# A change to a kernel

A Trainium2 kernel in raw Bass. Each change is traced through the code before it is run; then its result is given, and at the end why.

## The inputs

From the reference program:

~~~python
D_MODEL = 1024
BATCH = 1
SEQ = 256
DEPTH = 1
MOBA_HEADS = 8
HEAD_DIM = 64
MOBA_WIDTH = MOBA_HEADS * HEAD_DIM
MOBA_BLOCK = 256
MOBA_TOPK = 3
MOBA_Q_CHUNK = 32
ROPE_THETA = 500000.0
ROPE_DIM = HEAD_DIM // 4
RWKV_HEADS = 8
RWKV_WIDTH = RWKV_HEADS * HEAD_DIM
RWKV_DECAY_LORA = 64
RWKV_AAA_LORA = 64
RWKV_GATE_LORA = 128
RWKV_SHIFT_WIDTH = 3 * RWKV_WIDTH + RWKV_DECAY_LORA + RWKV_AAA_LORA + RWKV_GATE_LORA
GN_EPS = 64e-5
IN_SIZES = (MOBA_WIDTH, MOBA_WIDTH, MOBA_WIDTH, RWKV_SHIFT_WIDTH, 2 * D_MODEL)
IN_WIDTH = sum(IN_SIZES)
PEER_HEADS = 8
PEER_NKEYS = 128
PEER_EXPERTS = PEER_NKEYS * PEER_NKEYS
PEER_QDIM = 256
PEER_HALF = PEER_QDIM // 2
PEER_TOPK = 16
PEER_CHUNK = 128
RMS_EPS = 1e-6
NEG_INF = -1e30
DEPTH_2 = 2
N_A = DEPTH_2 // 2
N_B = DEPTH_2 - N_A
H_A = 4
DK_A = D_MODEL // H_A
DV_A = 2 * DK_A
WIDTH_A = H_A * DV_A
CHUNK = 128
ROPE_BASE_A = 10000.0
H_B = 16
QK_NOPE = 128
QK_ROPE = 64
V_HEAD = 128
Q_LORA = 768
KV_LORA = 512
Q_BLOCK = 128
def setup_inputs(seed=0):
    out = dict(first_inputs(seed))
    for name, value in second_inputs(seed + 1).items():
        if name != "x":
            out[name + "_2"] = value
    return out
def setup_inputs(seed=0):
    import zlib
    import numpy as np
    out = dict(_drawn_inputs(seed))
    spreads = {}
    factors = {'b_ada': 3.608,
     'norm1_g': 5.059,
     'q_norm_g': 8.0,
     'k_norm_g': 8.0,
     'rwkv_w2': 6.539,
     'rwkv_k_k': 7.695,
     'rwkv_k_a': 4.041,
     'rwkv_ln_g': 8.0,
     'rwkv_ln_b': 32.715,
     'norm2_g': 3.908,
     'b_q_norm_2': 8.0,
     'kv_norm_2': 8.0}
    for name, (base, spread) in spreads.items():
        noise = np.random.default_rng([zlib.crc32(name.encode()), seed]).standard_normal(out[name].shape)
        drawn = base * np.exp(spread * noise) if base else spread * noise
        out[name] = __import__('jax').numpy.asarray(drawn.astype(out[name].dtype))
    for name, factor in factors.items():
        out[name] = (out[name] * factor).astype(out[name].dtype)
    return out
~~~

## The kernel

This version passes the check below. Parts that the changes do not touch are left out, as marked.

~~~python
import concourse.bass as bass
from concourse import mybir
from concourse.alu_op_type import AluOpType as ALU
from contextlib import ExitStack
import numpy as np
F32 = mybir.dt.float32
F32R = mybir.dt.float32r
I32 = mybir.dt.int32
U32 = mybir.dt.uint32
ACT = mybir.ActivationFunctionType
AX = mybir.AxisListType
P = 128
T = 256
# ... lines 14 to 47 left out
BASE = MANY * PIECE
PEER_BASE = FEW * PIECE
ARENA = 36200
# ... lines 51 to 65 left out
    for _ in range(4):
# ... lines 67 to 87 left out
CHUNKS = chunk_order()
LATER = CHUNKS.index(("a_qk", 0))
def chunk_size(c):
    kt, nf, _ = WEIGHTS[CHUNKS[c][0]]
# ... lines 92 to 101 left out
        elif c in mixed:
# ... lines 103 to 111 left out
def chunk_rounds():
    n, rounds = [0] * MANY, []
    for c in range(len(CHUNKS)):
# ... lines 115 to 122 left out
def dma_order():
    lo, hi = CHUNKS.index(("in_v", 0)), CHUNKS.index(("adr", 15)) + 1
    def free(c):
        return chunk_before(c) + (0.5 if CHUNKS[c][0] == "adr" else -1.5)
    return list(range(lo)) + sorted(range(lo, hi), key=free) + list(range(hi, len(CHUNKS)))
# ... lines 128 to 135 left out
        self.at, self.bank, self.zero, self.dry = {}, {}, zero, True
    def on(self, name):
        if self.dry:
            return self.at.get(name, (self.zero, 1))
        return self.at[name]
class Lane:
    def __init__(self, q, sem, marks):
        self.q, self.sem, self.marks, self.n, self.met = q, sem, marks, 0, {}
    def wait_ge(self, sem, v):
        if v > self.met.get(sem.name, 0):
            self.met[sem.name] = v
            self.q.wait_ge(sem, v)
    def up(self, name=None):
        self.n += 1
        if name is not None:
            self.mark(name)
        return self.sem, 1
    def mark(self, name):
        self.marks.at[name] = (self.sem, self.n)
    def last(self):
        return self.sem, self.n
class Arena:
    def __init__(self, t, lo, hi):
        self.t, self.at, self.hi = t, lo, hi
    def take(self, n):
        o = self.at
        self.at += n
        assert self.at <= self.hi, (self.at, self.hi)
        return self.t[:, o:o + n]
# ... lines 165 to 168 left out
def bc(ap, n):
    return ap.unsqueeze(1).broadcast_to([P, n, T])
# ... lines 171 to 176 left out
class Mem:
    def __init__(self, nc, ctx, D, out):
        def sbuf(name, shape, dt=F32):
            return ctx.enter_context(nc.sbuf_tensor(name, shape, dt))
        def sem(name):
            return ctx.enter_context(nc.semaphore(name))
        self.D, self.out = D, out
        self.ar, self.con, self.vec = sbuf("ar", [P, ARENA]), sbuf("con", [P, C1W]), sbuf("vec", [P, VECW])
# ... lines 185 to 187 left out
        self.RL = sbuf("RL", [P, 16 * T], F32R)[:, :].rearrange("p (k t) -> p k t", k=16)
        self.WH, self.WL = sbuf("WH", [P, NS * PIECE], F32R), sbuf("WL", [P, NS * PIECE], F32R)
        self.ps = [ctx.enter_context(nc.psum_tensor(f"ps{i}", [P, 512], F32)) for i in range(8)]
        self.pe_done, self.dve_done, self.act_done, self.pool_done = (
# ... lines 192 to 197 stand in the diff
        self.peer()
        self.layer_a()
        self.layer_b()
    def cst(self, name, lo=0, hi=None):
        o, w = C1[name]
        return self.con[:, o + lo:o + (w if hi is None else hi)]
    def vc(self, name, i=0, n=1):
        o, _ = VEC[name]
        return self.vec[:, o + i:o + i + n]
    def m4(self, name):
        return self.cst(name).unsqueeze(1).broadcast_to([P, 4, P])
    def tile(self, name):
        return self.ps[self.marks.bank.get(name, 0)][:, :]
    def chunk(self, c):
        s = chunk_slot(c)
        o = s * PIECE if c >= LATER or s < FEW else self.extra_at + (s - FEW) * PIECE
        return self.ar[:, o:o + chunk_size(c)]
    def loaded(self, c):
        return self.slot_loaded[chunk_slot(c)], 16 * ROUND[c]
    def front(self):
        ar = self.ar
        A = Arena(ar, FEW * PIECE, ARENA)
        self.cA, self.sA, self.tS = A.take(T), A.take(T), A.take(256).rearrange("p (q i) -> p q i", q=4)
        self.cwide = ar[:, A.at:A.at + 1024]
# ... lines 222 to 229 left out
        self.XN = ar[:, xn_at:xn_at + 2048].rearrange("p (k t) -> p k t", k=8)
        self.XM = ar[:, xn_at + 2048:xn_at + 4096].rearrange("p (k t) -> p k t", k=8)
# ... lines 232 to 238 left out
        R = Arena(ar, prep_at, A.at)
# ... lines 240 to 245 left out
        L = Arena(ar, lora_at, lora_at + 1536)
# ... lines 247 to 252 left out
        S = Arena(ar, places_at, A.at)
# ... lines 254 to 259 left out
        Q = Arena(ar, st_at, st_at + 2048)
# ... lines 261 to 263 left out
        self.sqH, self.rsH = ar[:, places_at:places_at + 2048].rearrange("p (k t) -> p k t", k=8), self.Ysq[:, 0, :]
        self.MIX = ar[:, prep_at:prep_at + 2048].rearrange("p (k t) -> p k t", k=8)
# ... lines 266 to 270 left out
    def peer(self):
        ar, RH, RL = self.ar, self.RH, self.RL
        third = 32 * T
        self.H = ar[:, PEER_BASE:PEER_BASE + 3 * third].rearrange("p (i t) -> p i t", t=T)
        at = PEER_BASE + 2 * third
        self.Qp = Arena(ar, at, ARENA).tiles(16)
        self.S = ar[:, at + 4096:at + 8192].rearrange("p (a g n) -> p a g n", a=2, g=16)
        M = Arena(ar, at, at + 4096)
        self.cand = M.take(2048).rearrange("p (h x) -> p h x", h=8)
        self.top = M.take(256).rearrange("p (g k) -> p g k", g=16)
        self.ti = M.take(256).bitcast(U32).rearrange("p (g k) -> p g k", g=16)
        self.tif = M.take(256).rearrange("p (h a k) -> p h a k", h=8, a=2)
        self.bs = M.take(128).rearrange("p (h k) -> p h k", h=8)
        self.bj = M.take(128).bitcast(U32).rearrange("p (h k) -> p h k", h=8)
        self.raw, self.fi = M.take(128).bitcast(U32), M.take(128)
# ... lines 286 to 294 stand in the diff
        B = Arena(self.ar, BASE, ARENA)
        K2B = B.take(512)
        self.keep = B.at
        K2 = B.take(2048)
        self.K2, self.K2B = K2, K2B
        self.cosA, self.sinA, self.dec = K2[:, 0:T], K2[:, T:2 * T], K2[:, 512:2048]
        self.cosB, self.sinB = K2B[:, 0:T], K2B[:, T:2 * T]
        self.QK = B.tiles(16)
        self.V2 = B.take(4096).rearrange("p (t f) -> p t f", t=2)
        self.Gs = B.tiles(16)
        self.tb = [B.tiles(4) for _ in range(2)]
        self.sgA = [B.tiles(2) for _ in range(2)]
        self.PT = [B.take(384) for _ in range(4)]
        self.meanA, self.rsdA = B.take(T), B.take(T)
        self.diag = [B.take(128) for _ in range(8)]
# ... lines 310 to 312 left out
    def layer_b(self):
        B = Arena(self.ar, self.keep, ARENA)
        self.kr, self.Kn = B.tiles(2), B.tiles(16)
        self.V3 = B.take(4096).rearrange("p (t f) -> p t f", t=2)
        self.Qr = B.tiles(8)
        at = B.at
        self.Qn = B.tiles(16)
        Bn = Arena(self.ar, at, B.at)
        self.lat, self.Ql, self.sq6 = Bn.tiles(4), Bn.tiles(6), Bn.tiles(6)
        self.rsdB, self.meanB = B.take(T), B.take(T)
        self.sr = B.tiles(2)
        self.sgB = [B.tiles(2) for _ in range(2)]
        self.att3 = [B.take(384) for _ in range(3)], [B.take(384) for _ in range(2)]
        self.GB = B.tiles(16)
        self.lnB = flat(self.V3)[:, 0:2048].rearrange("p (k t) -> p k t", k=8)
class Feed:
    def __init__(self, split):
        self.split, self.issued, self.taken, self.ni, self.nt = split, 0, 0, 0, 0
    def take(self):
        while self.issued < len(CHUNKS) and self.ni - self.nt < NS and self.issued - self.taken < FEW:
            name, j = CHUNKS[self.issued]
            if name not in RAW:
                if self.split is not None:
                    self.split(self.ni, name, j)
                self.ni += 1
            self.issued += 1
        n = self.nt
        if CHUNKS[self.taken][0] not in RAW:
            self.nt += 1
        self.taken += 1
        return n
def low_on_gpsimd(name, j):
    return name == "in_g" or name == "u" and j < 32 and j % 4 != 3
def split_views(m, n, name, j):
    kt, nf, _ = WEIGHTS[name]
    c = CHUNKS.index((name, j))
# ... lines 349 to 355 left out
        kt, nf, _ = WEIGHTS[SPLIT[x][0]]
# ... lines 357 to 362 left out
        for _ in range(2 * nf - 1):
# ... lines 364 to 372 left out
        for _ in range(3):
# ... lines 374 to 387 left out
    for _ in range(n):
        next(steps, None)
def finish(steps):
    for _ in steps:
        pass
def beside(main, side, ratio):
    due = 0.0
    for _ in main:
        due += ratio
        while due >= 1:
            due -= 1
            next(side, None)
def tensor_program(q, m):
    p = Lane(q, m.pe_done, m.marks)
    on, cst, small = m.marks.on, m.cst, m.small
    ident, ones, blk = cst("ident"), cst("ones"), cst("blk")
    RH, RL = m.RH, m.RL
# ... lines 405 to 411 left out
        m.marks.bank[name] = b
        return m.ps[b][:, :]
    def bank(name, of=ring):
        b = of["ids"][of["at"] % len(of["ids"])]
        of["at"] = (of["at"] + 1) % len(of["ids"])
        return give(b, name)
    def mm(o, pairs, start=True, stop=True, skip=False):
        for i, (l, r) in enumerate(pairs):
            ins = q.matmul(o, l, r, start=start and i == 0, stop=stop and i == len(pairs) - 1, skip_group_check=skip)
        return ins
# ... lines 422 to 426 left out
    def take():
        n = feed.take()
        name, j = SPLIT[n]
        _, _, h, l, halves = split_views(m, n, name, j)
        return n, h, l, halves
# ... lines 432 to 480 left out
    def colsum(tile, x, nk, need):
        p.wait_ge(*on(need))
        mm(bank(tile)[:, 0:T], [(ones, x[:, k, :]) for k in range(nk)]).then_inc(*p.up(tile))
    def tile_sums(tag, f, last, sq, x=None):
# ... lines 485 to 490 left out
        ins = mm(b[:, T:2 * T], [(ones, sq[:, f, :])], start=f == 0 and x is None, stop=f == last, skip=True)
        if f == last:
            ins.then_inc(*p.up((tag, "sums")))
    def blksum(tag, src, need):
        s2 = flat(src)
        for f in range(2):
            b = bank((tag, f))
            p.wait_ge(*on(need))
            mm(b, [(blk, s2[:, f * 512:(f + 1) * 512])]).then_inc(*p.up((tag, f)))
# ... lines 500 to 504 left out
    def spread(tag, rows, need):
# ... lines 506 to 508 left out
        for g in range(2):
            if g == 1:
                p.wait_ge(*p.last())
            for f, o in zip(range(0, 4, 2), banks):
                s = slice(32 * (f + g), 32 * (f + g) + 32)
                mm(o[:, g * w:(g + 1) * w], [(cst("spread")[s, :], rows[s, :])]).then_inc(*p.up((tag, f)))
    def ada(j):
# ... lines 516 to 520 left out
        p.wait_ge(*m.loaded(c))
# ... lines 522 to 531 left out
    def attention(tag, heads, dv, parts, vof, base, pts, scs, need):
        def scores(h):
# ... lines 534 to 538 left out
            mm(b[:, 128:384], [(x[:, 128:256], k[:, 0:256]) for x, k in pr]).then_inc(*p.up((tag, "sc", h)))
# ... lines 540 to 545 left out
        def values(h):
# ... lines 547 to 550 left out
            mm(b[o:o + dv, 128:256], [(vof(h, 1), pts[h % 2][:, 256:384])], start=False).then_inc(*p.up((tag, "va", h)))
# ... lines 552 to 655 left out
    def states():
        ST, U, WT = m.ST, m.U0, m.WT
        beT, kdT, vT = (m.turned[n] for n in ("be", "kd", "v"))
        for c in range(8):
# ... lines 660 to 681 left out
            if c < 7:
                p.wait_ge(*on(("out", ("ws", c, 1))))
                outer(bs, beT, lambda par, k, f: U[rb:rb + 32, hf, par, k, :], False).then_inc(*p.up(("state mm", c)))
            if c % 4 == 3:
# ... lines 686 to 688 left out
                for g in gs:
                    p.wait_ge(*on(("out", ("ar", g))))
# ... lines 691 to 714 left out
    def partners(f):
# ... lines 716 to 719 left out
        mm(b, [(cst("rotA"), m.qk[:, f:f + 2, :])]).then_inc(*p.up(("rotA", f)))
    def y_sum(tag, hf, src, need):
        b = bank((tag, hf))
        p.wait_ge(*on(need))
        mm(b4(b), [(blk, src[:, :, hf * P:(hf + 1) * P])]).then_inc(*p.up((tag, hf)))
# ... lines 725 to 727 left out
    def front():
# ... lines 729 to 733 left out
        mm(bank(("norm1",))[:, 0:T], [(ones, m.rs)]).then_inc(*p.up(("norm1",)))
# ... lines 735 to 767 left out
        ring["ids"], ring["at"] = [0, 1, 2, 3, 4, 7], 0
# ... lines 769 to 779 left out
        at = attention("moba", 8, 64, lambda h: [(head(m.qk[:, 0:4, :], h), head(m.qk[:, 4:8, :], h))],
                       lambda h, kt: m.Vt[:, kt, 64 * h:64 * h + 64], lambda h: 64 * (h % 2), m.att1[1], m.att1[0],
                       ["qk ready"])
        for i, _ in enumerate(states()):
# ... lines 784 to 801 left out
        ring["ids"], ring["at"] = list(range(7)), 0
# ... lines 803 to 825 left out
        for _ in range(16):
# ... lines 827 to 829 left out
    def up(b_):
        for r in range(16):
            n, h, l, halves = take()
            tile = ("up", b_, r)
            b = bank(tile)
            for i, (x, z) in enumerate(halves):
                p.wait_ge(*on(("lo", n, i)))
                for e in range(2):
                    fs = slice(e * P, (e + 1) * P)
                    ins = mm3(b[:, e * T:(e + 1) * T], [(h[:, k, fs], l[:, k, fs], RH[:, k, :], RL[:, k, :])
                                                        for k in range(x, z)], start=i == 0 and e == 0,
                              stop=i == 1 and e == 1, skip=True)
                    if e == 0:
                        yield
# ... lines 844 to 858 stand in the diff
        for r in range(16):
            n, h, l, _ = take()
            p.wait_ge(*on(("hidden lo", b_, r)))
            xh, xl = m.HG[r % 2]
            end = b_ == 3 and r == 15
            for e, tt in ((0, 0), (1, 0), (0, 1), (1, 1)) if end else ((0, 0), (0, 1), (1, 0), (1, 1)):
                p.wait_ge(*on(("lo", n, e)))
                ts = slice(tt * P, (tt + 1) * P)
                for dh in range(2):
                    ds = slice(dh * 512, dh * 512 + 512)
                    ins = mm3(acc[tt * 2 + dh], [(xh[:, e, ts], xl[:, e, ts], h[:, e, ds], l[:, e, ds])],
                              start=b_ == 1 and r == 0 and e == 0, stop=end and e == 1)
                ins.then_inc(*p.up(("down", b_, r)))
                if end and e == 1:
                    p.mark(("down tokens", tt))
                if tt == 1:
                    p.mark(("used", n, e))
                yield
    def peer():
        proj("wq", 0, by="xs2")
        feed.take()
        p.wait_ge(*m.loaded(CHUNKS.index(("sub", 0))))
        p.wait_ge(*on(("out", ("wq", 14))))
        sub = m.chunk(CHUNKS.index(("sub", 0)))
        for tt in range(2):
            for g in range(0, 16, 4):
                tile = ("keys", tt, g)
                b = bank(tile)
                for k in range(4):
                    ins = mm(b[:, k * P:(k + 1) * P], [(m.Qp[:, g + k, tt * P:(tt + 1) * P], sub[:, (g + k) * P:(g + k + 1) * P])])
                ins.then_inc(*p.up(tile))
        p.mark("sub used")
        ring["ids"], ring["at"] = [0, 1, 2, 3], 0
        finish(up(0))
        finish(up(1))
        for tt in range(2):
            b = bank(("ids", tt))
            p.wait_ge(*on("routed"))
            for i in range(3):
                ins = q.transpose(b[:, i * P:(i + 1) * P], m.res[tt][i], ident)
# ... lines 899 to 912 stand in the diff
            holder[4 + i] = ("down", i)
        banks = [bank(("turn back", k)) for k in range(0, 8, 2)]
        for tt in range(2):
            p.wait_ge(*on(("out", ("down", 2 * tt))))
            p.wait_ge(*on(("out", ("down", 2 * tt + 1))))
# ... lines 918 to 922 left out
        ring["ids"], ring["at"] = list(range(7)), 0
# ... lines 924 to 932 left out
    def retention():
        proj("a_qk", 0, by="xs3")
        steps = tok_steps("a_v", 0)
        for h in range(4):
# ... lines 937 to 940 left out
            mm(b[:, 0:256], [(k[:, d, 0:128], x[:, d, :]) for d in range(2)])
            mm(b[:, 256:384], [(k[:, d, 128:256], x[:, d, 128:256]) for d in range(2)]).then_inc(*p.up(("ret", h)))
        finish(steps)
        steps = proj_steps("a_g", 0)
        for j in range(8):
            some(steps, 4)
            if j < 4:
# ... lines 948 to 950 left out
                for tt in range(2):
                    b = bank(("ret o", j, tt))
                    mm(b, [(w[:, tt * P:(tt + 1) * P], m.V2[:, 0, c])] + [(w[:, 256:384], m.V2[:, 1, c])] * tt
                       ).then_inc(*p.up(("ret o", j, tt)))
            elif j >= 5:
                for h in (0, 1) if j == 5 else (j - 4,):
                    for f in range(0, 4, 2):
# ... lines 958 to 960 left out
                        for g in range(2):
                            for tt in range(2):
                                o = g * T + tt * P
                                ins = mm(b[:, o:o + P], [(m.oT[h][:, tt, (f + g) * P:(f + g + 1) * P], m.diag[2 * h + tt])])
# ... lines 965 to 968 left out
    def rotB(tag, x, need):
# ... lines 970 to 972 left out
        mm(b[:, 0:n * T], [(cst("rotB"), x)]).then_inc(*p.up((tag, "rot")))
# ... lines 974 to 997 left out
        for _ in attention("mla", 16, 128, parts, lambda h, kt: m.V3[:, kt, h * P:(h + 1) * P], lambda h: 0, m.att3[1],
                           m.att3[0], ["qr roped"]):
# ... lines 1000 to 1008 left out
def scalar_program(q, m):
    a = Lane(q, m.act_done, m.marks)
    on, cst, vc, small, tile = m.marks.on, m.cst, m.vc, m.small, m.tile
    RH, RL = m.RH, m.RL
    def AC(o, x, f, name=None, apart=False, **k):
        if not apart:
            a.wait_ge(*a.last())
        q.activation(o, x, f, **k).then_inc(*a.up(name))
    def hi(n, name, j):
        c, src, h, l, halves = split_views(m, n, name, j)
        a.wait_ge(*m.loaded(c))
        for i, (x, z) in enumerate(halves):
            if n >= NS:
                a.wait_ge(*on(("used", n - NS, half_over(n, i))))
            q.activation(h[:, x:z, :], src[:, x:z, :], ACT.Copy).then_inc(*a.up(("hi", n, i)))
# ... lines 1024 to 1026 left out
    def copies(dst):
        def each(t, f, n):
            a.wait_ge(*on(t))
            q.activation(dst[:, f:f + n, :], tile(t)[:, 0:n * T].rearrange("p (n t) -> p n t", n=n),
                         ACT.Copy).then_inc(*a.up(("out", t)))
        return each
    def token_copies(dst):
        def each(t, tt, f, n):
            a.wait_ge(*on(t))
            q.activation(dst[:, tt, f:f + n], tile(t)[:, 0:n], ACT.Copy).then_inc(*a.up(("out", t)))
        return each
    def split_act(tag, src, k0, *need):
# ... lines 1039 to 1041 left out
        for x in range(0, nk, 4):
            z = min(x + 4, nk)
            q.activation(RH[:, k0 + x:k0 + z, :], src[:, x:z, :], ACT.Copy).then_inc(*a.up((tag, "hi", x)))
# ... lines 1045 to 1052 left out
        AC(o, x, ACT.Sqrt, name, scale=1.0 / n, bias=cst("eps", eps, eps + 1))
# ... lines 1054 to 1057 left out
    def ada_rows(j):
# ... lines 1059 to 1061 left out
        q.activation(m.ada_rows[j % 2], tile(("ada", j))[:, 0:256], ACT.Copy).then_inc(*a.up(("out", ("ada", j))))
# ... lines 1063 to 1093 left out
    def front():
# ... lines 1095 to 1114 left out
        for _ in range(7):
# ... lines 1116 to 1194 left out
        at = attention("moba", 8, evac, m.att1[1], m.att1[0])
# ... lines 1196 to 1215 left out
        for x in range(0, 8, 4):
            some(steps, 8)
            a.wait_ge(*on(("mix", x + 2)))
            q.activation(RH[:, x:x + 4, :], m.MIX[:, x:x + 4, :], ACT.Copy).then_inc(*a.up(("mixs", "hi", x)))
# ... lines 1220 to 1232 left out
    def turned(nm):
        for h in range(2):
            t = ("turned", nm, h)
            a.wait_ge(*on(t))
            AC(m.turned[nm][:, h, :], tile(t), ACT.Copy, ("out", t))
    def beside_recurrence():
        yield from walk_tok("in_v", feed, token_copies(m.Vt))
        def queries(t, f, n):
# ... lines 1241 to 1244 left out
            q.activation(m.qk[:, f:f + n, :], b, ACT.Copy, scale=vc("kg" if i else "qg")).then_inc(*a.up(("out", t)))
        yield
        qk = walk("in_qk", feed, queries)
        for nm in ("v", "al", "be", "kd"):
            if nm == "v":
                a.wait_ge(*on("bonus ready"))
# ... lines 1251 to 1256 left out
        def half_tanh(t, f, n):
            a.wait_ge(*on(t))
            a.wait_ge(*on(("yk", 3) if f < 4 else ("ar", 3) if f < 8 else ("wt", 3)))
# ... lines 1260 to 1263 left out
        for _ in range(16):
# ... lines 1265 to 1267 left out
    def group(g):
# ... lines 1269 to 1271 left out
        def copy(o, t, b):
            a.wait_ge(*on(t))
            q.activation(o, b, ACT.Copy).then_inc(*a.up(("out", t)))
# ... lines 1275 to 1297 left out
    def up(b_):
        for r in range(16):
            feed.take()
            yield
            yield
            yield
            t = ("up", b_, r)
            a.wait_ge(*on(t))
            if b_ == 3:
                a.wait_ge(*on("ids ready"))
            elif b_ == 2:
                a.wait_ge(*on(("hidden lo", 1, r)))
            i0 = 32 * PLACE[b_] + 2 * r
            q.activation(m.H[:, i0:i0 + 2, :], tile(t).rearrange("p (n t) -> p n t", n=2),
                         ACT.Gelu).then_inc(*a.up(("out", t)))
# ... lines 1313 to 1319 stand in the diff
                a.wait_ge(*on(("down", before, 14 + r)))
            i0 = 32 * PLACE[b_] + 2 * r
            q.activation(m.HG[r % 2][0], m.H[:, i0:i0 + 2, :], ACT.Copy).then_inc(*a.up(("hidden hi", b_, r)))
        pair(0)
        for r in range(16):
            feed.take()
            if r < 15:
                pair(r + 1)
# ... lines 1328 to 1333 stand in the diff
            for _ in range(4):
                yield
            for _ in range(2):
                yield
            gf = m.res[tt][2].rearrange("p (h k) -> p h k", h=8)
            a.wait_ge(*on(("best", tt)))
            AC(gf, gf, ACT.Exp, ("best exp", tt))
# ... lines 1341 to 1345 left out
    def peer():
        proj("wq", copies(m.Qp))
        feed.take()
        for tt in range(2):
            for g in range(0, 16, 4):
                t = ("keys", tt, g)
                a.wait_ge(*on(t))
                AC(m.S[:, tt, g:g + 4, :], b4(tile(t)), ACT.Copy, ("out", t))
        r = routing()
# ... lines 1355 to 1361 stand in the diff
        finish(down(2, 0))
        finish(down(3, 2))
        for tt in range(2):
            a.wait_ge(*on(("down tokens", tt)))
            AC(m.ot[:, tt, 512:1024], m.ps[4 + tt * 2 + 1][:, :], ACT.Copy, ("out", ("down", tt * 2 + 1)))
        for k in range(0, 8, 2):
            a.wait_ge(*on(("x peer", k + 1)))
            q.activation(RH[:, k:k + 2, :], m.X[:, k:k + 2, :], ACT.Copy).then_inc(*a.up(("xs3", "hi", k)))
        barrier(2)
    def retention():
        proj("a_qk")
        def values(t, tt, f, n):
            a.wait_ge(*on(t))
            i = 4 * (f // 512) + 2 * (f // 256 % 2) + tt
            q.activation(m.V2[:, tt, f:f + n], tile(t)[:, 0:n], ACT.Copy,
# ... lines 1377 to 1384 left out
        def heads_out(h):
            o = (8 + 4 * h) % 16
            a.wait_ge(*on(("o retention", h)))
            q.activation(RH[:, o:o + 4, :], m.oA[:, 4 * h:4 * h + 4, :], ACT.Copy).then_inc(*a.up(("os", "hi", h)))
        steps = walk("a_g", feed, silu)
        for j in range(8):
            some(steps, 4)
            if j < 4:
                for tt in range(2):
# ... lines 1394 to 1396 left out
                    AC(m.tb[tt][:, 0:2, :], pairs(tile(t)), ACT.Square, ("o squared", j), accum_out=m.o_squares[:, i:i + 1])
                    q.activation(m.oT[j][:, tt, :], tile(t), ACT.Copy).then_inc(*a.up(("out", t)))
            if j == 3:
                a.wait_ge(*a.last())
# ... lines 1401 to 1413 left out
    def layer_norm(l, sq, mean, rsd):
        tag = ("ln", l)
        AC(small[:, 48:49], cst("eps", 0, 1), ACT.Sqrt)
        a.wait_ge(*on((tag, "sums")))
        AC(mean, m.ps[7][:, 0:T], ACT.Square, (tag, "mean squared"), scale=1.0 / 1024)
        root(rsd, (tag, "var"), rsd, 1, 2, (tag, "root"))
    def mla():
        def with_squares(dst, tag, at, *need):
            def each(t, f, n):
# ... lines 1423 to 1427 left out
                q.activation(dst[:, g:g + 2, :], b, ACT.Copy).then_inc(*a.up(("out", t)))
            return each
        def sum_root(tag, n):
            root(m.rsdB, (tag, "ms"), tile((tag, "ms"))[:, 0:T], n, 0, (tag, "root"))
            a.mark(("out", (tag, "ms")))
        def gate(t, f, n):
            i = f // 2
            a.wait_ge(*on(t))
            if i >= 2:
                a.wait_ge(*on(("out", ("b_g", f - 4))))
            q.activation(m.sgB[i % 2], pairs(tile(t)), ACT.Tanh, scale=0.5).then_inc(*a.up(("tanh b", f)))
# ... lines 1439 to 1454 left out
        def heads_out(i):
            o = (8 + 2 * i) % 16
            a.wait_ge(*on(("o gated", i)))
            q.activation(RH[:, o:o + 2, :], m.Qn[:, 2 * i:2 * i + 2, :], ACT.Copy).then_inc(*a.up(("os2", "hi", i)))
        at = attention("mla", 16, lambda h, b, name: AC(m.Qn[:, h, :], b[:, 0:256], ACT.Copy, name), m.att3[1], m.att3[0])
        for i, _ in enumerate(at):
# ... lines 1461 to 1476 left out
def vector_program(q, m):
    v = Lane(q, m.dve_done, m.marks)
    on, cst, vc, small, mod, tile = m.marks.on, m.cst, m.vc, m.small, m.mod, m.tile
    RH, RL = m.RH, m.RL
    def TT(o, x, y, op, name=None):
        v.wait_ge(*v.last())
        q.tensor_tensor(o, x, y, op).then_inc(*v.up(name))
    def TS(o, x, s1, s2, op0, op1, name=None):
        v.wait_ge(*v.last())
# ... lines 1486 to 1489 left out
    def STT(o, x, s, y, op0, op1, name=None):
        v.wait_ge(*v.last())
        q.scalar_tensor_tensor(o, x, s, y, op0, op1).then_inc(*v.up(name))
    def CP(o, x, name=None):
        v.wait_ge(*v.last())
        q.tensor_copy(o, x).then_inc(*v.up(name))
    def REC(o, x, name=None):
        v.wait_ge(*v.last())
# ... lines 1498 to 1521 left out
    def scaled(tag, dst, x, scale, rsd, k0, k1):
        v.wait_ge(*v.last())
# ... lines 1524 to 1534 left out
    def attention(tag, heads, scaled_scores, scs):
        def scores(h):
# ... lines 1537 to 1544 left out
            v.wait_ge(*v.last())
            q.reduce_max(n[:, 0:1], s[:, 0:128], AX.X, negate=True).then_inc(*v.up())
            q.reduce_max(n[:, 1:2], s[:, 128:384], AX.X, negate=True).then_inc(*v.up((tag, "max", h)))
        def weights(h):
# ... lines 1549 to 1552 left out
            v.wait_ge(*v.last())
# ... lines 1554 to 1567 left out
    def front():
# ... lines 1569 to 1595 left out
        for _ in range(7):
            feed.take()
        v.wait_ge(*v.last())
# ... lines 1599 to 1622 left out
        def keyed(x):
            v.wait_ge(*v.last())
# ... lines 1625 to 1651 left out
        v.wait_ge(*v.last())
# ... lines 1653 to 1666 left out
        at = attention("moba", 8, scaled_scores, m.att1[0])
        scaled_0 = y_scaled(0)
        for i, _ in enumerate(states()):
# ... lines 1670 to 1735 left out
    def beside_recurrence():
        yield from walk_tok("in_v", feed)
        for f in range(0, 4, 2):
# ... lines 1739 to 1741 left out
            q.tensor_tensor(m.Aa[:, f:f + 2, :], pairs(tile(t)), m.zv[:, f:f + 2, :], ALU.mult).then_inc(*v.up("bonus ready"))
# ... lines 1743 to 1745 left out
        for _ in range(4):
# ... lines 1747 to 1751 left out
    def dot_chunks():
        for j in range(16):
# ... lines 1754 to 1756 left out
            v.wait_ge(*m.loaded(c))
# ... lines 1758 to 1763 left out
    def queries(i):
# ... lines 1765 to 1773 left out
        if 6 <= i < 10:
# ... lines 1775 to 1777 left out
            v.wait_ge(*on("rope ready"))
# ... lines 1779 to 1790 left out
    def y_scaled(hf):
# ... lines 1792 to 1796 left out
        v.wait_ge(*v.last())
# ... lines 1798 to 1806 left out
    def group(g):
# ... lines 1808 to 1828 left out
        masked(m.AR[g], ("ar", g), "m32i")
# ... lines 1830 to 1841 left out
    def states():
        ST, U, Yy = m.ST, m.U0, m.Yy
        v.wait_ge(*v.last())
        q.memset(ST[:, 0, :, :], 0.0).then_inc(*v.up(("state", 0)))
        tS = m.tS
        for c in range(8):
# ... lines 1848 to 1855 left out
            if c < 7:
                v.wait_ge(*on(("state mm", c)))
                TT(tS, tile(("state", c))[:, 0:256].rearrange("p (q i) -> p q i", q=4), ST[:, c, :, :], ALU.add,
                   ("out", ("state", c)))
                TT(ST[:, c + 1, :, :], tS, m.state_decay[:, :, c:c + 1].broadcast_to([P, 4, 64]), ALU.mult, ("state", c + 1))
# ... lines 1861 to 1867 left out
    def up(b_):
        for _ in range(16):
            feed.take()
            yield
# ... lines 1872 to 1904 stand in the diff
            h, l = m.HG[r % 2]
            v.wait_ge(*on(("hidden hi", b_, r)))
            i0 = 32 * PLACE[b_] + 2 * r
            q.tensor_tensor(l, m.H[:, i0:i0 + 2, :], h.bitcast(F32), ALU.subtract).then_inc(*v.up(("hidden lo", b_, r)))
        pair(0)
        for r in range(16):
            feed.take()
            if r < 15:
                pair(r + 1)
            yield
            yield
            yield
            yield
    def top16(rows):
        n = len(rows)
        for r in range(2):
            s8 = slice(8 * r, 8 * r + 8)
            for i, (src, vals, idx) in enumerate(rows):
                v.wait_ge(v.sem, v.n - n + 1 if r else v.n - i)
                q.max(vals[:, s8], src).then_inc(*v.up())
            for i, (src, vals, idx) in enumerate(rows):
                v.wait_ge(v.sem, v.n - n + 1)
                q.max_index(idx[:, s8], vals[:, s8], src).then_inc(*v.up())
            if r == 0:
                for i, (src, vals, idx) in enumerate(rows):
                    v.wait_ge(v.sem, v.n - n + 1)
                    q.match_replace(src, vals[:, s8], src, -3.0e38).then_inc(*v.up())
    def routing():
        S, top, ti, tif, cand, bs, bj = m.S, m.top, m.ti, m.tif, m.cand, m.bs, m.bj
        for tt in range(2):
# ... lines 1935 to 1939 left out
            for h in range(0, 8, 4):
                v.wait_ge(*v.last())
                q.tensor_tensor(cand[:, h:h + 4, :].rearrange("p h (a b) -> p h a b", a=16),
                                tv[:, h:h + 4, 0, :].unsqueeze(3).broadcast_to([P, 4, 16, 16]),
                                tv[:, h:h + 4, 1, :].unsqueeze(2).broadcast_to([P, 4, 16, 16]), ALU.add).then_inc(*v.up())
                v.wait_ge(*v.last())
# ... lines 1946 to 1948 left out
            TT(gf, bs, bs[:, :, 0:1].broadcast_to([P, 8, 16]), ALU.subtract, ("best", tt))
# ... lines 1950 to 1952 left out
            TT(gf, gf, small[:, 40:48].unsqueeze(2).broadcast_to([P, 8, 16]), ALU.mult)
# ... lines 1954 to 1957 left out
            for a in range(2):
                v.wait_ge(*v.last())
# ... lines 1960 to 1964 left out
                TT(o3, m.fi.unsqueeze(2).broadcast_to([P, 128, 16]),
                   cst("iota", 0, 16).unsqueeze(1).broadcast_to([P, 128, 16]), ALU.is_equal)
                yield
                v.wait_ge(*v.last())
                o4 = oh.rearrange("p (h x k) -> p h x k", h=8, k=16)
                q.tensor_tensor(o4, o4, tif[:, :, a, :].unsqueeze(2).broadcast_to([P, 8, 16, 16]), ALU.mult).then_inc(*v.up())
                yield
                v.wait_ge(*v.last())
                q.reduce_sum(m.res[tt][a], o3, AX.X).then_inc(*v.up("routed"))
                yield
    def peer():
# ... lines 1976 to 1979 left out
        beside(up(0), r, 0.25)
        beside(up(1), r, 0.25)
        finish(r)
        for tt in range(2):
            t = ("ids", tt)
            ts = slice(tt * P, (tt + 1) * P)
# ... lines 1986 to 1999 stand in the diff
            v.wait_ge(*on(("down tokens", tt)))
            CP(m.ot[:, tt, 0:512], m.ps[4 + tt * 2][:, :], ("out", ("down", tt * 2)))
        for k in range(0, 8, 2):
            t = ("turn back", k)
# ... lines 2004 to 2007 left out
            v.mark(("out", t))
# ... lines 2009 to 2012 left out
        v.mark("xs3")
# ... lines 2014 to 2019 left out
    def layer_norm(l, tag, sq, mean, rsd, out):
# ... lines 2021 to 2037 left out
        v.mark(tag)
    def retention():
# ... lines 2040 to 2055 left out
        for h in range(4):
# ... lines 2057 to 2063 left out
            v.wait_ge(*v.last())
# ... lines 2065 to 2069 left out
        def gated(h):
# ... lines 2071 to 2075 left out
            v.mark(("o retention", h))
# ... lines 2077 to 2081 left out
        for j in range(8):
            some(steps, 4)
            if j == 3:
                v.wait_ge(*on("o roots"))
                REC(m.o_squares, m.o_squares)
                v.wait_ge(*v.last())
# ... lines 2088 to 2107 left out
    def rms(tag, x, nk, gname):
        v.wait_ge(*on((tag, "root")))
        REC(m.rsdB, m.rsdB)
        v.wait_ge(*v.last())
# ... lines 2112 to 2121 left out
    def mla():
# ... lines 2123 to 2135 left out
        def gate(t, f, n):
            v.wait_ge(*on(("tanh b", f)))
            STT(m.GB[:, f:f + 2, :], m.sgB[f // 2 % 2], 1.0, pairs(tile(t)), ALU.add, ALU.mult, ("out", t))
# ... lines 2139 to 2147 left out
        fill = chain(walk("uqn", feed, None, range(1, 8)), walk("b_g", feed, gate, range(1, 8)))
        def gated(i):
            o = m.Qn[:, 2 * i:2 * i + 2, :]
            v.wait_ge(*on(("out", ("mla", "va", 2 * i + 1))))
            STT(o, o, 0.5, m.GB[:, 2 * i:2 * i + 2, :], ALU.mult, ALU.mult, ("o gated", i))
        def scaled_scores(h, s, b):
            STT(s, b[:, 0:384], float(192.0 ** -0.5), cst("mask3"), ALU.mult, ALU.add)
# ... lines 2155 to 2159 left out
        for i, _ in enumerate(attention("mla", 16, scaled_scores, m.att3[0])):
            some(fill)
            if i % 3 == 2 and i // 3 >= 11:
                gated(i // 3 - 11)
# ... lines 2164 to 2168 left out
        v.mark("os2")
# ... lines 2170 to 2175 left out
    v.mark("dve end")
def gpsimd_program(q, m):
    g = Lane(q, m.pool_done, m.marks)
    on, cst, small = m.marks.on, m.cst, m.small
# ... lines 2180 to 2188 left out
    def barrier(n):
        g.mark(("all", n, "pool"))
# ... lines 2191 to 2195 left out
    take_until(CHUNKS.index(("wq", 0)))
    barrier(1)
    take_until(CHUNKS.index(("v", 16)))
    barrier(2)
    barrier(3)
    g.mark("pool end")
def sync_program(q, m):
    s = Lane(q, m.stored, m.marks)
    on = m.marks.on
    q.dma_start(m.Xt[:, :], m.D["xT"]).then_inc(m.x_load, 16)
    for c in dma_order():
        name, j = CHUNKS[c]
        before = chunk_before(c)
        if before is not None:
            b_name, b_j = CHUNKS[before]
            if b_name in ("ada", "adr"):
                s.wait_ge(*on((b_name, b_j)))
            elif b_name == "sub":
                s.wait_ge(*on("sub used"))
            else:
                s.wait_ge(*on(("lo", SPLIT.index((b_name, b_j)), 1)))
        if c == CHUNKS.index(("in_rkv", KRV[1])):
            for dst, src in ((m.lw[:, 0:512], m.D["w2a2"]), (m.lw[:, 512:1024], m.D["g2"]), (m.con[:, C1A:], m.D["con"][:, C1A:]),
                             (m.sA.bitcast(I32), m.D["pos"]), (m.w0[0:1, :], m.D["w0row"])):
                q.dma_start(dst, src).then_inc(m.lora_loads, 16)
            s.wait_ge(*on(("ada sum", 7)))
            q.dma_start(m.cwide, m.D["cwide"]).then_inc(m.c_load, 16)
# ... lines 2223 to 2228 stand in the diff
            for dst, x, z in ((m.K2[:, 0:512], 0, 512), (m.K2B, 512, 1024), (m.K2[:, 512:2048], 1024, 2560)):
                q.dma_start(dst, m.D["con2"][:, x:z]).then_inc(m.table_loads, 16)
        q.dma_start(m.chunk(c), m.D[name][j]).then_inc(m.slot_loaded[chunk_slot(c)], 16)
    for k in range(0, 8, 2):
        s.wait_ge(*on(("result", k + 1)))
        q.dma_start(m.out[:, k * T:(k + 2) * T], m.Xt[:, k * T:(k + 2) * T]).then_inc(m.stored, 16)
# ... lines 2235 to 2242 left out
    s.wait_ge(m.stored, 64)
SPLIT = [x for x in CHUNKS if x[0] not in RAW]
# ... lines 2245 to 2267 left out
def constants():
# ... lines 2269 to 2297 left out
    put("iota", col * np.ones((P, 1)))
# ... lines 2299 to 2328 left out
    def tile(w, nf):
        k, f = w.shape
        kt, nch = k // P, f // (nf * P)
        return np.ascontiguousarray(w.reshape(kt, P, nch, nf * P).transpose(2, 1, 0, 3)).reshape(nch, P, kt * nf * P)
# ... lines 2333 to 2360 left out
    up = i["kv_w_up_2"].reshape(512, 16, 256)
# ... lines 2362 to 2413 left out
~~~

## The check

Each version is built for the chip and then run in the instruction-level simulator with its race detector on. The run must end, and the outputs must be finite and agree with the reference within bounds. A version can fail by a data race, a semaphore race, a deadlock, NaN or inf, wrong values, a read of memory that it has not written, or a refusal by the build. The simulator fills memory that was never written with NaN and refuses most reads of bytes that still belong to an earlier tile.

## Change 1, to the kernel above

~~~diff
--- before.py
+++ after.py
@@ -192,6 +192,8 @@
             sem(n) for n in ("pe_done", "dve_done", "act_done", "pool_done"))
         self.vec_load, self.x_load, self.con_load, self.lora_loads, self.c_load, self.table_loads, self.stored = (
             sem(n) for n in ("vec_load", "x_load", "con_load", "lora_loads", "c_load", "table_loads", "stored"))
+        self.gate_stored, self.gate_loaded = ([sem(f"gate{i}_{n}") for i in range(k)] for n, k in (("stored", 2), ("loaded", 4)))
+        self.far = nc.dram_tensor("far_gates", [P, 64 * T], F32, kind="Internal").ap()
         self.slot_loaded = [sem(f"slot{i}_loaded") for i in range(MANY)]
         self.marks = Marks(self.vec_load)
         self.front()
@@ -286,9 +288,11 @@
         self.res = [[M.take(128) for _ in range(3)] for _ in range(2)]
         B = Arena(ar, PEER_BASE + 3 * third, ARENA)
         self.ids = B.take(3 * T).rearrange("p (a t) -> p a t", a=3)
-        self.rows_j = [B.take(128 * 8).rearrange("p (t j) -> p t j", t=8) for _ in range(2)]
-        self.eq_i = [B.take(64 * 8).rearrange("p (t i) -> p t i", t=8) for _ in range(2)]
-        self.rows_i = [B.take(64 * 8).rearrange("p (t i) -> p t i", t=8) for _ in range(2)]
+        at = B.at
+        self.rows_j = [B.take(P * 8).rearrange("p (t j) -> p t j", t=8) for _ in range(2)]
+        self.rows_i = [B.take(P * 4).rearrange("p (t i) -> p t i", t=4) for _ in range(2)]
+        self.gate_out = [B.take(512) for _ in range(2)]
+        self.gate_in = [ar[:, at + 1024 * k:at + 1024 * k + 1024] for k in range(4)]
         self.HG = [(RH[:, 8 + 2 * i:10 + 2 * i, :], RL[:, 8 + 2 * i:10 + 2 * i, :]) for i in range(2)]
         self.ot = ar[:, PEER_BASE + third + 2048:PEER_BASE + third + 4096].rearrange("p (t d) -> p t d", t=2)
     def layer_a(self):
@@ -844,15 +848,14 @@
                 ins.then_inc(*p.up(tile))
                 p.mark(("used", n, i))
                 yield
-    def gate(g):
-        for t in range(0, T, 8):
-            b = bank(("gate", g, t)).rearrange("p (i t) -> p i t", t=8)
-            p.wait_ge(*on(("rows j", g, t)))
-            p.wait_ge(*on(("rows i", g, t)))
-            s = t // 8 % 2
-            for j in range(8):
-                ins = mm(b[:, :, j], [(m.rows_j[s][:, j, :], m.rows_i[s][:, j, :])])
-            ins.then_inc(*p.up(("gate", g, t)))
+    def gate():
+        for t in range(0, T, 4):
+            b = bank(("gate", t)).rearrange("p (i t) -> p i t", t=4)
+            p.wait_ge(*on(("rows j", t // 8 * 8)))
+            p.wait_ge(*on(("rows i", t)))
+            for j in range(4):
+                ins = mm(b[:, :, j], [(m.rows_j[t // 8 % 2][:, t % 8 + j, :], m.rows_i[t // 4 % 2][:, j, :])])
+            ins.then_inc(*p.up(("gate", t)))
             yield
     acc = [m.ps[4 + i][:, :] for i in range(4)]
     def down(b_):
@@ -899,14 +902,12 @@
             ins.then_inc(*p.up(("ids", tt)))
         for i in range(4):
             p.wait_ge(*on(("out", holder[4 + i])))
-        g0 = gate(0)
-        beside(up(3), g0, 0.5)
-        finish(g0)
+        g = gate()
+        beside(up(3), g, 1)
+        finish(g)
         finish(down(1))
         finish(up(2))
-        g1 = gate(1)
-        beside(down(0), g1, 0.5)
-        finish(g1)
+        finish(down(0))
         finish(down(2))
         finish(down(3))
         for i in range(4):
@@ -1313,7 +1314,7 @@
             yield
     def down(b_, before=None):
         def pair(r):
-            a.wait_ge(*on(("gated", b_ // 2, T - 8)))
+            a.wait_ge(*on(("gated", b_ // 2)))
             if r >= 2:
                 a.wait_ge(*on(("down", b_, r - 2)))
             elif before is not None:
@@ -1328,6 +1329,18 @@
             yield
             yield
             yield
+            yield
+    def far_gates():
+        for t in range(0, T, 4):
+            s, o = t // 8 % 2, t // 4 % 2 * T
+            b = ("gate", t)
+            if o == 0 and t >= 16:
+                a.wait_ge(m.gate_stored[s], 16 * (t // 16))
+            a.wait_ge(*on(b))
+            AC(m.gate_out[s][:, o:o + T], tile(b)[:, T:2 * T], ACT.Copy, ("far gate", t))
+            if o > 0:
+                a.wait_ge(*a.last())
+                q.dma_start(m.far[:, 64 * (t - 4):64 * (t + 4)], m.gate_out[s]).then_inc(m.gate_stored[s], 16)
             yield
     def routing():
         for tt in range(2):
@@ -1355,7 +1368,9 @@
         beside(up(0), r, 0.25)
         beside(up(1), r, 0.25)
         finish(r)
-        finish(up(3))
+        g = far_gates()
+        beside(up(3), g, 1)
+        finish(g)
         finish(down(1))
         finish(up(2))
         finish(down(0, 1))
@@ -1872,33 +1887,45 @@
             yield
             yield
             yield
-    def gate(g):
-        def build(t):
-            s = t // 8 % 2
+    def gate():
+        def rows_j(t):
             if t >= 16:
-                v.wait_ge(*on(("gate", g, t - 16)))
-            elif g > 0:
-                v.wait_ge(*on(("gate", g - 1, T + t - 16)))
+                v.wait_ge(*on(("gate", t - 12)))
             v.wait_ge(*on("ids ready"))
-            q.tensor_tensor(m.eq_i[s], cst("iota", 64 * g, 64 * g + 64).unsqueeze(1).broadcast_to([P, 8, 64]),
-                            m.ids[:, 0, t:t + 8].unsqueeze(2).broadcast_to([P, 8, 64]),
-                            ALU.is_equal).then_inc(*v.up(("eq", g, t)))
-            q.tensor_tensor(m.rows_j[s], cst("iota").unsqueeze(1).broadcast_to([P, 8, P]),
+            q.tensor_tensor(m.rows_j[t // 8 % 2], cst("iota").unsqueeze(1).broadcast_to([P, 8, P]),
                             m.ids[:, 1, t:t + 8].unsqueeze(2).broadcast_to([P, 8, P]),
-                            ALU.is_equal).then_inc(*v.up(("rows j", g, t)))
-            v.wait_ge(*on(("eq", g, t)))
-            q.tensor_tensor(m.rows_i[s], m.eq_i[s], m.ids[:, 2, t:t + 8].unsqueeze(2).broadcast_to([P, 8, 64]),
-                            ALU.mult).then_inc(*v.up(("rows i", g, t)))
-        build(0)
+                            ALU.is_equal).then_inc(*v.up(("rows j", t)))
+        def rows_i(t):
+            if t >= 8:
+                v.wait_ge(*on(("gate", t - 8)))
+            v.wait_ge(*on("ids ready"))
+            for x in range(4):
+                q.tensor_scalar(m.rows_i[t // 4 % 2][:, x, :], cst("iota"), m.ids[:, 0, t + x:t + x + 1],
+                                m.ids[:, 2, t + x:t + x + 1], ALU.is_equal, ALU.mult).then_inc(*v.up(("rows i", t)))
+        rows_j(0)
+        rows_i(0)
+        for t in range(0, T, 4):
+            n = t + 4
+            if n < T:
+                if n % 8 == 0:
+                    rows_j(n)
+                rows_i(n)
+            hv = m.H[:, 0:64, t:t + 4]
+            b = ("gate", t)
+            v.wait_ge(*on(("far gate", t)))
+            v.wait_ge(*on(("out", ("up", 1, 15))))
+            q.tensor_tensor(hv, hv, tile(b)[:, 0:T].rearrange("p (i t) -> p i t", t=4), ALU.mult).then_inc(*v.up(("gated", 0)))
+            v.mark(("out", b))
+            yield
+    def far_gated():
         for t in range(0, T, 8):
-            if t + 8 < T:
-                build(t + 8)
-            hv = m.H[:, 32 * g:32 * g + 64, t:t + 8]
-            b = ("gate", g, t)
-            v.wait_ge(*on(b))
-            v.wait_ge(*on(("out", ("up", 1 + g, 15))))
-            q.tensor_tensor(hv, hv, tile(b).rearrange("p (i t) -> p i t", t=8), ALU.mult).then_inc(*v.up(("gated", g, t)))
-            v.mark(("out", b))
+            k = t // 16
+            hv = m.H[:, 32:96, t:t + 8].rearrange("p i (b t) -> p i b t", b=2)
+            v.wait_ge(m.gate_loaded[k % 4], 16 * (k // 4 + 1))
+            v.wait_ge(*on(("out", ("up", 2, 15))))
+            q.tensor_tensor(hv, hv, m.gate_in[k % 4][:, 64 * (t % 16):64 * (t % 16) + 512].rearrange("p (b i t) -> p i b t", b=2, t=4),
+                            ALU.mult).then_inc(*v.up(("gated", 1, t)))
+            v.mark(("gated", 1))
             yield
     def down(b_):
         def pair(r):
@@ -1986,14 +2013,14 @@
             v.wait_ge(*on(t))
             CP(m.ids[:, :, ts], tile(t)[:, 0:384].rearrange("p (a t) -> p a t", a=3), ("out", t))
         v.mark("ids ready")
-        g0 = gate(0)
-        beside(up(3), g0, 0.5)
-        finish(g0)
+        g = gate()
+        beside(up(3), g, 1)
+        finish(g)
         finish(down(1))
         finish(up(2))
-        g1 = gate(1)
-        beside(down(0), g1, 0.5)
-        finish(g1)
+        g = far_gated()
+        beside(down(0), g, 0.5)
+        finish(g)
         finish(down(2))
         finish(down(3))
         for tt in range(2):
@@ -2223,6 +2250,14 @@
         if c == CHUNKS.index(("wo", 0)):
             s.wait_ge(*on(("moba", "sc", 7)))
             q.dma_start(m.Xt[:, :], m.D["xT"]).then_inc(m.x_load, 16)
+        if c == CHUNKS.index(("u", 32)):
+            s.wait_ge(*on(("gate", T - 4)))
+            for x in range(2):
+                s.wait_ge(m.gate_stored[x], 16 * (T // 16))
+        for k in range(4) if (name, j) == ("u", 32) else range(j, j + 1) if name == "v" and 4 <= j < 16 else ():
+            if k >= 4:
+                s.wait_ge(*on(("gated", 1, 16 * (k - 4) + 8)))
+            q.dma_start(m.gate_in[k % 4], m.far[:, 1024 * k:1024 * k + 1024]).then_inc(m.gate_loaded[k % 4], 16)
         if c == LATER + FEW:
             s.wait_ge(*on(("hidden lo", 0, 15)))
             s.wait_ge(*on(("hidden lo", 2, 0)))
~~~

### Trace

1. Hunks in order.
- Mem: six semaphores (gate_stored ×2, gate_loaded ×4) and a DRAM tensor `far` [128, 16384].
- peer layout: eq_i is removed, rows_i becomes [P,4,128] ×2, gate_out is 512 ×2, and gate_in is four 1024-column views from `at`.
- PE `gate()`: 64 banks of 4 tokens × 128 rows. Calls become `beside(up(3), g, 1)` and a plain `down(0)`.
- ACT: `pair` waits on ("gated", b//2). `far_gates` copies bank columns 256:512 to gate_out and stores them.
- DVE: `gate` builds the rows and multiplies H rows 0:64. `far_gated` multiplies H rows 32:96 from gate_in.
- SP: reloads gate_in at u 32 and at v 4..15.

2. Space. The old region took 2048+1024+1024 = 4096 columns. The new one takes 2048 (rows_j) + 1024 (rows_i) + 1024 (gate_out) = 4096. gate_in covers at..at+4096, so gate_in 0 and 1 lie on rows_j, 2 on rows_i and 3 on gate_out. `ids` lies below `at` and is untouched.

3. Is gate_in loaded over live rows? At u 32 SP waits on ("gate", 252), the last PE read of rows_j and rows_i. It also waits for both gate_stored at 16*16 = 256. There are 32 stores, 16 per s, each adding 16, so 256 means every store has landed. Both the overlay and the DRAM read after write are closed there.

4. Does the u 32 wait deadlock? The CHUNKS table is left out. The v loads named 4..15 are meant for block 0, and gpsimd stops at ("v", 16), just before down(1). Both fit j = 16*block + r, so u 32 opens up(2). PE, ACT and DVE all finish their gate generators before down(1), so SP waits on work that does not need u 32.

5. rows_j, written by DVE. At t=16 it waits gate 4, since slot 0 last served gates 0 and 4. At t=24 it waits gate 12. At t=248 it waits gate 236, the last user of tokens 232..239. rows_i at t=8 waits gate 0 and at t=252 waits gate 244, each the previous use of its slot. The four tensor_scalar marks leave the last one standing, and PE waits on it before reading.

6. The tensor_scalar computes (iota == ids[0]) * ids[2] per partition, with [P,1] fp32 scalars. Contraction with rows_j over partitions gives bank element (i, t) at i*4 + t. Columns 0:256 hold i 0..63 and columns 256:512 hold i 64..127.

7. Bank sharing. ACT reads columns 256:512 and DVE reads 0:256 of one bank. The Trainium skill's PSUM page makes two engines on one bank and quadrant a collision even on disjoint columns. DVE waits on ("far gate", t), the increment of the ACT copy itself, so the reads are serial. `v.mark(("out", b))` follows the DVE read and frees the bank after both.

8. gate_out reuse. t=0 writes columns 0:256 of s=0, t=4 writes 256:512, then `a.wait_ge(*a.last())` and the store to far columns 0:512. t=16 returns to s=0 and waits stored[0] ≥ 16. t=24 waits stored[1] ≥ 16. t=240 waits stored[0] ≥ 240, its fifteenth store. These counts hold.

9. gate_loaded. k=0..3 are issued at u 32. For k=4 SP waits ("gated", 1, 8), the last use of gate_in[0]. k=15 waits ("gated", 1, 184), the last use of k=11. DVE waits 16*(k//4+1), so k=4 waits 32. One load at a time is in flight per semaphore.

10. Could v 4 on SP wait for DVE work that itself waits for v 4? DVE does two far_gated steps per r of down(0), since four yields at 0.5 make two. The space implies a lookahead of about three chunks for the loads, but v j is split only at r = j-1, when 2j-2 steps are done. SP needs 2j-6 steps. No cycle shows.

11. The final gated marks: ("gated", 0) is overwritten up to t=252. ("gated", 1) is marked each trip and ends at t=248. ACT pair waits on the last of each, so no hidden copy starts on ungated H.

12. Layout of the far gates in memory. Token block t0 fills far columns 64*t0 .. 64*t0+255 in order (i, t). A 512-column piece for 8 tokens is therefore (b, i, t) with b outermost.
- hv is `m.H[:, 32:96, t:t + 8].rearrange("p i (b t) -> p i b t", b=2)`, shape [P, 64, 2, 4].
- The other operand is `.rearrange("p (b i t) -> p b i t", b=2, t=4)`, shape [P, 2, 64, 4].
Is the pairing right? Both carry 512 elements, but in different order. Stream element 4 in hv is i=0, b=1, t=0, which is H row 32, token t+4. In the gate view it is b=0, i=1, t=0, the gate of expert row 65 for token t. Stream element 256 in hv is i=32, b=0, while the gate view gives b=1, i=0. Only a few groups line up, such as the first four elements.

13. Does anything later undo this? `far` is stored block by block, the load copies straight columns, and no other view permutes them. The input order should have been i, b, t to match hv. So nearly every gate of blocks 2 and 3 meets the wrong hidden value, on all 32 trips.

14. Would the build stop it? The two shapes differ as [64, 2, 4] against [2, 64, 4]. The Trainium skill does not say that tensor_tensor compares shapes rather than element counts. The passing code always gives equal shapes, which leaves a refusal possible but unshown.

15. Effect if it runs. Gates are sparse: 8 heads × 16 picks per token. Misplaced gates weight the wrong experts for about half of the expert table, and down(2) and down(3) add that into the residual. Values stay finite, since all bytes are written.

16. Weighing. Semaphores, overlays, bank order and counts close on the printed lines. The axis order of the far gate operand is wrong on every schedule. The forecast is finite wrong values, with a shape refusal at build as the main alternative.

Verdict before the run: it gives wrong values (chance of passing: 4 in 100).

### Result

The version passed the check. It also gave the right result on a Trainium2 chip.

## Why change 1 passed

A near version failed with a data race:

~~~text
RaceCondition: Single-core race (core 0)
READ(ar) without proper synchronization with prior op WRITE(ar) which is DVE instruction #1078, but this READ is only synchronized with DVE instructions through #1077.
Prior Instruction I-4909 : DVE TensorTensor wait:S[act_done]>=493 out=[dt.float32@ar_set+6396:[[36200, 128], [256, 64], [1, 4]]] in=[dt.float32@ar_set+6396:[[36200, 128], [256, 64], [1, 4]], dt.float32@ps1_set:[[512, 128], [1, 256]]] op=AluOpType.mult  update:S[dve_done]++1
[cut]
~~~

From that version to this one:

~~~diff
--- before.py
+++ after.py
@@ -1315,5 +1315,5 @@
     def down(b_, before=None):
         def pair(r):
-            a.wait_ge(*on(("gated", b_ // 2, T - 8)))
+            a.wait_ge(*on(("gated", b_ // 2)))
             if r >= 2:
                 a.wait_ge(*on(("down", b_, r - 2)))
@@ -1915,5 +1915,5 @@
             v.wait_ge(*on(("far gate", t)))
             v.wait_ge(*on(("out", ("up", 1, 15))))
-            q.tensor_tensor(hv, hv, tile(b)[:, 0:T].rearrange("p (i t) -> p i t", t=4), ALU.mult).then_inc(*v.up(("gated", 0, t)))
+            q.tensor_tensor(hv, hv, tile(b)[:, 0:T].rearrange("p (i t) -> p i t", t=4), ALU.mult).then_inc(*v.up(("gated", 0)))
             v.mark(("out", b))
             yield
@@ -1926,4 +1926,5 @@
             q.tensor_tensor(hv, hv, m.gate_in[k % 4][:, 64 * (t % 16):64 * (t % 16) + 512].rearrange("p (b i t) -> p i b t", b=2, t=4),
                             ALU.mult).then_inc(*v.up(("gated", 1, t)))
+            v.mark(("gated", 1))
             yield
     def down(b_):
~~~

The easiest place to break was the handover of H from the gating multiply to the copies for `down`. `gate()` now steps by 4, so the last multiply is at t=252. The old name `("gated", b_ // 2, T - 8)` is the t=248 mark.

In the near version that name still existed for g=0 but was one multiply short. The message fits. The write starts at `ar` offset 6396, with pattern [256, 64], [1, 4], reads 256 columns of `ps1`, and is DVE #1078. The read is ordered only through #1077. No build runs between the two last multiplies, so t=248 is #1077 and t=252 is #1078. The reader is cut from the message; it is likely the ScalarE copy of `m.H` in `pair`.

This version marks `("gated", 0)` on every trip, and `self.marks.at[name] = (self.sem, self.n)` keeps the last, t=252. `v.mark(("gated", 1))` does the same for the far half, whose step is still 8. The rule that a name resolves to its last mark comes from the code.

The far operand is also right: `.rearrange("p (b i t) -> p i b t", b=2, t=4)` yields [P, 64, 2, 4], the order of `hv`.

The trace in hindsight. Step 12 went wrong. It quotes the far gate view as ending in `p b i t`, but the printed line is `"p (b i t) -> p i b t"`. The left side gives the order in memory, block outermost; the right side permutes it to match `"p i (b t) -> p i b t"`. Both operands are [P, 64, 2, 4], and each gate meets its own row and token. Rereading the line character by character would have shown this. Step 13 ("no other view permutes them"), the shape mismatch in step 14 and the wrong weights in steps 15 and 16 all rest on that misquote.

Step 11 closed the real risk correctly, in two lines, from the last-mark rule and the final t values. It did not compare `T - 8` with the new step of 4. Step 10 took the lookahead of about three chunks as implied by the space. Two printed bounds on it, in `Feed.take`, are `self.ni - self.nt < NS` and `self.issued - self.taken < FEW`, but the values of `NS` and `FEW` are not printed. The counts in steps 2, 5, 8 and 9 stand.

To carry over. When a producer loop's step changes, check that every wait naming its last trip still names the last one. Before calling an axis order wrong, copy the rearrange string exactly and write out both resulting shapes.
